# A change to a kernel

A Trainium2 kernel in Tile for eight cores. Each change is traced through the code before it is run; then its result is given, and at the end why.

## The inputs

From the reference program:

~~~python
D_MODEL = 1024
BATCH = 1
SEQ = 512
DEPTH = 1
LRU_WIDTH = 1024
LRU_HEADS = 16
LRU_HEAD_DIM = LRU_WIDTH // LRU_HEADS
LRU_CONV = 4
LRU_C = 8.0
HYENA_WIDTH = 1024
HYENA_ORDER = 2
HYENA_CONV = 3
FILTER_EMB = 33
FILTER_BANDS = (FILTER_EMB - 1) // 2
FILTER_HIDDEN = 64
DECAY_FAST = 0.3
DECAY_SLOW = 1.5
DECAY_TARGET = 1e-2
N_BRANCHES = 2
IN_COLS = 2 * LRU_WIDTH + (HYENA_ORDER + 1) * HYENA_WIDTH + N_BRANCHES * D_MODEL
N_EXPERTS = 16
CAPACITY_FACTOR = 2
D_FF_EXPERT = 2 * D_MODEL
EPS = 1e-6
kernel_name = "hybrid_rglru_hyena_ecmoe_encoder"
~~~

The reference program's inputs, by name, type and shape, before any split over the cores:

~~~text
x: bfloat16 [1, 512, 1024]
g_mix: bfloat16 [1, 1024]
w_in: bfloat16 [1, 1024, 7168]
conv_a_w: bfloat16 [1, 4, 1024]
conv_a_b: bfloat16 [1, 1024]
lru_w_r: bfloat16 [1, 2, 16, 64, 64]
lru_b_r: bfloat16 [1, 2, 1024]
lru_w_i: bfloat16 [1, 2, 16, 64, 64]
lru_b_i: bfloat16 [1, 2, 1024]
lru_lambda: bfloat16 [1, 2, 1024]
w_a_out: bfloat16 [1, 1024, 1024]
conv_b_w: bfloat16 [1, 3, 3072]
conv_b_b: bfloat16 [1, 3072]
filt_w1: bfloat16 [1, 33, 64]
filt_b1: bfloat16 [1, 64]
filt_w2: bfloat16 [1, 64, 64]
filt_b2: bfloat16 [1, 64]
filt_w3: bfloat16 [1, 64, 4096]
filt_freq: bfloat16 [1, 2, 64]
filt_bias: bfloat16 [1, 2, 1024]
w_b_out: bfloat16 [1, 1024, 1024]
w_o: bfloat16 [1, 1024, 1024]
g_ffn: bfloat16 [1, 1024]
w_router: bfloat16 [1, 1024, 16]
w_gate: bfloat16 [1, 16, 1024, 2048]
w_up: bfloat16 [1, 16, 1024, 2048]
w_down: bfloat16 [1, 16, 2048, 1024]
g_final: bfloat16 [1024]
~~~

## The kernel

This version passes the check below. Parts that the changes do not touch are left out, as marked.

~~~python
import math
import ml_dtypes
import numpy as np
import concourse.bass as bass
from concourse.libnrt import ArmIdentity, get_dma_mask_from_physical
from concourse import mybir
ALL = ("core_a", "core_b", "hbm")
BF = mybir.dt.bfloat16
FH = mybir.dt.float16
F32 = mybir.dt.float32
ACT = mybir.ActivationFunctionType
ALU = mybir.AluOpType
AX = mybir.AxisListType
EPS = 1e-6
SQ = 8.0
CONTIG = "R (a b) f -> S (R a) b f"
GROUPS = [list(range(8))]
XS = 64.0
DEPTH = 5
def input_shard_spec():
    return {
        "conv_a_w": (None, None, ALL),
        "conv_a_b": (None, ALL),
        "lru_w_r": (None, None, ALL, None, None),
        "lru_b_r": (None, None, ALL),
        "lru_w_i": (None, None, ALL, None, None),
        "lru_b_i": (None, None, ALL),
        "lru_lambda": (None, None, ALL),
        "filt_bias": (None, None, ALL),
        "w_a_out": (None, None, ALL),
        "w_b_out": (None, None, ALL),
        "w_o": (None, None, ALL),
        "w_gate": (None, ALL, None, None),
        "w_up": (None, ALL, None, None),
        "w_down": (None, ALL, None, None),
    }
def _consts():
    n = np.arange(512)
    ph = 2.0 * np.pi * (((2 * n[:, None] + 1) * (2 * n[None, :] + 1)) % 4096) / 4096.0
    dft = np.cos(ph).reshape(4, 128, 512).transpose(1, 0, 2).reshape(128, 2048).astype(np.float16)
    ident = np.eye(128).astype(np.float16)
    identx = (np.eye(128) * XS).astype(np.float16)
    identb = np.eye(128).astype(ml_dtypes.bfloat16)
    tri = (np.arange(128)[:, None] < np.arange(128)[None, :]).astype(np.float16)
    al = (np.pi * (2 * n + 1) / 2048.0).reshape(4, 128).T
    t = n.reshape(4, 128).T
    sgn = np.where(np.arange(128) % 2 == 0, 1.0, -1.0)[:, None]
    cf = np.concatenate(
        [np.cos(al) / 32.0, np.sin(al) / 32.0, -np.sin(al) / 32.0, -t / 511.0, sgn], 1
    ).astype(np.float32)
    cf2 = np.concatenate([np.eye(128), np.tile(np.arange(64)[None, :], (128, 1)), np.arange(128)[:, None] % 64], 1).astype(np.float32)
    tt = np.linspace(0.0, 1.0, 512)
    w = 2.0 * math.pi / 512 * n
    f = np.linspace(1e-4, 15, 16)
    z = np.concatenate([tt[:, None], np.cos(w[:, None] * f), -np.sin(w[:, None] * f)], 1)
    z = np.ascontiguousarray(np.concatenate([z, np.ones((512, 1))], 1).T).astype(np.float32)
    dl = np.abs(np.linspace(math.log(1e-2) / 1.5, math.log(1e-2) / 0.3, 1024)).astype(np.float32)
    dcy = np.concatenate([-tt[:, None] * dl[None, :], -(tt + 1.0 / 511)[:, None] * dl[None, :]], 0)
    dcy = np.exp(dcy).reshape(2, 4, 128, 8, 128).transpose(3, 2, 0, 1, 4).reshape(1024, 1024).astype(np.float16)
    return dict(
        dec=dcy, dft=dft, ident=ident, identb=identb, tri=tri, cf=cf, cf2=cf2, z=z, identx=identx
    )
def kernel(tc, ins, outs):
    nc = tc.nc
    out = outs[0]
    cd = {k: nc.inline_tensor(a, name=f"cst_{k}") for k, a in _consts().items()}
    pid = nc.sync.partition_id()
    pidv = nc.vector.partition_id()
    with (
        tc.sbuf_pool(name="big", bufs=1) as bigp,
        tc.sbuf_pool(name="cst", bufs=1) as cp,
        tc.psum_pool(name="ps", bufs=8) as pp,
    ):
        def ps(shape=(128, 512), dt=F32):
            return pp.tile(list(shape), dt, name="ps")
        def big(kb, shape, dt, name):
            return bigp.tile(list(shape), dt, name=name, offset=int(kb * 1024))
        def sm(shape, dt, name):
            return cp.tile(list(shape), dt, name=name)
        S, A, P = nc.sync, nc.scalar, nc.gpsimd
        V, T = nc.vector, nc.tensor
        ET = mybir.EngineType
        with tc.manual_schedule(engines={ET.PE, ET.Activation, ET.DVE, ET.Pool, ET.SP}):
            x_sb = big(0, [128, 4, 1024], BF, "x_sb")
            xv = ins["x"][0].rearrange("(t p) d -> p t d", p=128)
            ident = sm([128, 128], FH, "ident")
            identb = sm([128, 128], BF, "identb")
            zt = big(30, [34, 512], F32, "zt")
            w1b = sm([34, 64], BF, "w1b")
            w2b = sm([65, 64], BF, "w2b")
            fqb = sm([65, 2, 64], BF, "fqb")
            prA = sm([16, 128], BF, "prA")
            prB = sm([32, 128], BF, "prB")
            cf = sm([128, 17], F32, "cf")
            pre = sm([128, 1], F32, "pre")
            zero = sm([128, 512], FH, "zero")
            tri = sm([128, 128], FH, "tri")
            identx = sm([128, 128], FH, "identx")
            iota = sm([128, 64], FH, "iota")
            cf2 = sm([128, 193], F32, "cf2")
            gfin = sm([128, 2, 64], BF, "gfin")
            nhalf = sm([128, 4], F32, "nhalf")
            V.memset(pre[:], 0.0)
            V.memset(zero[:], 0.0)
            V.memset(prA[:], 0.0)
            V.memset(prB[:], 0.0)
            w_in = big(16, [128, 7, 8, 128], BF, "w_in")
            wv = ins["w_in"][0].rearrange("(k p) (g c) -> p k g c", p=128, c=1024)
            def load_win(g):
                S.dma_start(out=w_in[:, g], in_=wv[:, :, g, bass.ds(pid * 128, 128)])
            own = lambda ap3: ap3[:, :, bass.ds(pid * 128, 128)]
            def warm(n):
                d = ps()
                for _ in range(n):
                    T.matmul(d[:], zero[:, 0:128], zero[:], start=True, stop=True)
# ... lines 116 to 122 left out
            A.dma_start(out=w2b[0:64, :], in_=ins["filt_w2"][0])
            nc.scalar.activation(pre[:], pre[:], ACT.Sin)
            P.dma_start(out=fqb[:], in_=ins["filt_freq"][0:1].broadcast_to([65, 2, 64]))
            P.dma_start(out=w1b[0:33, :], in_=ins["filt_w1"][0])
# ... lines 127 to 135 left out
            S.dma_start(
                out=prB[9:18, :],
                in_=ins["conv_b_w"][0].rearrange("k (g c) -> (k g) c", c=1024)[:, bass.ds(pid * 128, 128)],
            )
            S.dma_start(
                out=prB[18:21, :],
                in_=ins["conv_b_b"][0].rearrange("(g c) -> g c", g=3)[:, bass.ds(pid * 128, 128)],
            )
            load_win(2)
# ... lines 145 to 151 left out
            dec = big(44, [128, 2, 4, 128], FH, "dec")
            S.dma_start(out=dec[:].rearrange("p d t c -> p (d t c)"), in_=cd["dec"][bass.ds(pid * 128, 128), :])
            dft = big(32, [128, 2, 4, 512], FH, "dft")
            S.dma_start(out=dft[:, 0].rearrange("p b c -> p (b c)"), in_=cd["dft"][:, :])
# ... lines 156 to 161 left out
            for tl, nm in ((wb, "w_b_out"), (wa, "w_a_out"), (wo, "w_o")):
                S.dma_start(out=tl[:], in_=ins[nm][0].rearrange("(p k) c -> p k c", p=128))
            S.dma_start(out=wr[:], in_=ins["w_router"][0, bass.ds(pid * 128, 128), :])
            S.dma_start(
                out=gfin[:],
                in_=ins["g_final"].rearrange("(h d) -> h d", h=2)[None, :, bass.ds(pid * 64, 64)].broadcast_to(
                    [128, 2, 64]
                ),
            )
            MAGIC = 12582912.0
# ... lines 172 to 175 left out
            def reduce_arg(l, mps):
                V.tensor_scalar(mv[l][:], mps[:], MAGIC, MAGIC, op0=ALU.add, op1=ALU.subtract)
                V.tensor_tensor(mu[l][:], mps[:], mv[l][:], op=ALU.subtract)
            warm(9)
# ... lines 180 to 193 left out
            )
            V.tensor_scalar(rs[:], ss[:], 1.0 / 1024, EPS, op0=ALU.mult, op1=ALU.add)
            P.tensor_tensor(rs[:], rs[:], nhalf[:], op=ALU.pow)
            for gi, nm in enumerate(("lru_w_r", "lru_w_i")):
# ... lines 198 to 203 left out
            V.scalar_tensor_tensor(w2[:], w2b[:], 1.0 / (2.0 * math.pi), fqb[:, 1], op0=ALU.mult, op1=ALU.mult)
            nc.scalar.activation(h1[0:64, :], mu[0][:], ACT.Sin, scale=6.283185)
            V.tensor_copy(pca[:], p_ps[:])
            tps = [ps((128, 2, 512), FH) for _ in range(4)]
# ... lines 208 to 219 left out
            for k in range(8):
                if k in (2, 5, 7):
                    nc.scalar.activation(xnT[:, k, :], tps[k // 2][:, k % 2], ACT.Copy, scale=pca[:, k : k + 1])
                else:
                    V.tensor_scalar(xnT[:, k, :], tps[k // 2][:, k % 2], pca[:, k : k + 1], None, op0=ALU.mult)
                if k == 1:
                    V.tensor_scalar(mv[1][:], mp1[:], MAGIC, MAGIC, op0=ALU.add, op1=ALU.subtract)
                if k == 4:
                    V.tensor_tensor(mu[1][:], mp1[:], mv[1][:], op=ALU.subtract)
                if k == 5:
                    nc.scalar.activation(h2[:, 0:512], mu[1][:], ACT.Sin, scale=6.283185)
            V.tensor_copy(pc[:], pb_ps[:])
            hs = sm([128, 2], F32, "hs")
            hs2 = sm([128, 2], F32, "hs2")
            nc.scalar.activation(hs[:], pca[:, 8:10], ACT.Softplus, scale=-1.0)
            axp = sm([128, 515], FH, "axp")
            P.memset(axp[:, 0:2], 0.0)
# ... lines 237 to 249 left out
            def proj(g):
                p = ps()
                for k in range(8):
                    T.matmul(p[:], w_in[:, g, k, :], xnT[:, k, :], start=(k == 0), stop=(k == 7))
                return p
            def convb_mm(i):
                p = ps()
                for k in range(3):
                    T.matmul(p[:], dg[:, 4 + 3 * k + i, :], hyp[:, i, k : k + 512], start=(k == 0), stop=(k == 2))
                return p
            def convb_out(i, p, dst):
                if i == 0:
                    nc.scalar.activation(dst, p[:], ACT.Identity, bias=pc[:, 18:19])
                else:
                    nc.scalar.activation(dst, p[:], ACT.Identity, bias=cb16[:, i : i + 1], scale=1.0 / 16)
            w3v = w3b[:].rearrange("h (n d) c -> h d n c", n=2)
            pq = big(48, [128, 2, 4, 256], FH, "pq")
            def fmm(t):
                fps = ps()
                fv = fps[:].rearrange("p (d n c) -> p d n c", d=2, n=2)
                for d in range(2):
                    T.matmul(fv[:, d], h2[:, t * 128 + d : t * 128 + d + 128], w3v[:, d], start=True, stop=True)
                return fv
            def fdve(t, fv):
                hd = big(52 + 2 * (t % 2), [128, 2, 2, 128], FH, "hd")
                V.tensor_tensor(hd[:], fv, dec[:, :, t, None, :].broadcast_to([128, 2, 2, 128]), op=ALU.mult)
                hdf = hd[:].rearrange("p d n c -> p d (n c)")
                if t == 0:
                    V.tensor_tensor(hdf[0:1, 0], hdf[0:1, 0], fb[:], op=ALU.add)
                V.tensor_tensor(pq[:, 0, t, :], hdf[:, 0], hdf[:, 1], op=ALU.add)
                V.tensor_tensor(pq[:, 1, t, :], hdf[:, 1], hdf[:, 0], op=ALU.subtract)
            def s_half(t):
                V.tensor_scalar(dft[:, 1, t, :], dft[:, 0, t, ::-1], cf[:, 16:17], None, op0=ALU.mult)
# ... lines 283 to 311 left out
            for k in range(4):
                T.matmul(p[:], dg[:, k, :], axp[:, k : k + 512], start=(k == 0), stop=(k == 3))
            nc.scalar.activation(xa[:], p[:], ACT.Identity, bias=pc[:, 4:5])
            kre = big(68, [128, 4, 256], FH, "kre")
            kim = big(70, [128, 4, 256], FH, "kim")
            def spec(f):
                kp = ps()
                for a in range(2):
                    for t in range(4):
                        T.matmul(
                            kp[:, a * 256 : a * 256 + 256],
                            dft[:, a, t, f * 128 : f * 128 + 128],
                            pq[:, a, t, :],
                            start=(t == 0),
                            stop=(t == 3),
                        )
                return kp
            def rot(f, kp):
                k1 = big(92 + 2 * (f % 2), [128, 512], F32, "k1")
                nc.scalar.activation(k1[:, 0:256], kp[:, 0:256], ACT.Copy, scale=cf[:, f : f + 1])
                nc.scalar.activation(k1[:, 256:512], kp[:, 0:256], ACT.Copy, scale=cf[:, 4 + f : 5 + f])
                V.scalar_tensor_tensor(
                    kre[:, f, :], kp[:, 256:512], cf[:, 8 + f : 9 + f], k1[:, 0:256], op0=ALU.mult, op1=ALU.add
                )
                V.scalar_tensor_tensor(
                    kim[:, f, :], kp[:, 256:512], cf[:, f : f + 1], k1[:, 256:512], op0=ALU.mult, op1=ALU.add
                )
            def tr_z(zc):
                tps = ps((128, 512), FH)
                for t in range(4):
                    T.transpose(tps[:, t * 128 : t * 128 + 128], zc[:, t * 128 : t * 128 + 128], ident[:])
                zT = big(85, [128, 512], FH, "zT")
                V.tensor_copy(zT[:], tps[:])
                return zT
# ... lines 346 to 358 left out
            def fwd_out(hf, up_):
                u16 = big(88 + hf, [128, 2, 2, 128], FH, "u16")
                nc.scalar.copy(u16[:].rearrange("p a f c -> p (a f c)"), up_[:])
                return u16
            def spec_mul(n, hf, u16):
                kr = kre[:, None, 2 * hf : 2 * hf + 2, n * 128 : n * 128 + 128].broadcast_to([128, 2, 2, 128])
                ki = kim[:, None, 2 * hf : 2 * hf + 2, n * 128 : n * 128 + 128].broadcast_to([128, 2, 2, 128])
                ta = big(52 + hf, [128, 2, 2, 128], FH, "ta")
                tb = big(54 + hf, [128, 2, 2, 128], FH, "tb")
                y2 = big(90 + hf, [128, 2, 2, 128], FH, "y2")
                V.tensor_tensor(ta[:], u16[:], kr, op=ALU.mult)
                V.tensor_tensor(tb[:], u16[:, ::-1], ki, op=ALU.mult)
                V.tensor_tensor(y2[:, 0], ta[:, 0], tb[:, 0], op=ALU.add)
                V.tensor_tensor(y2[:, 1], ta[:, 1], tb[:, 1], op=ALU.subtract)
                return y2
            def inv(yp, hf, y2):
                for a in range(2):
                    for f in range(2):
                        T.matmul(
                            yp[:],
                            y2[:, a, f, :],
                            dft[:, a, 2 * hf + f, :],
                            start=(hf == 0 and a == 0 and f == 0),
                            stop=(hf == 1 and a == 1 and f == 1),
                        )
            aa = big(56, [128, 2, 512], F32, "aa")
# ... lines 385 to 388 left out
            def gate_mm(d, gi):
                gp = ps()
                T.matmul(gp[:], lw[:, d, gi, :], xa[:], start=True, stop=True)
                return gp
            def gate_out(gp, d, gi):
                nc.scalar.activation(
                    (aa, ti)[gi][:, d, :], gp[:], ACT.Tanh, scale=0.5, bias=hb[:, 2 * gi + d : 2 * gi + d + 1]
                )
            zT = tr_z(z0)
# ... lines 398 to 424 left out
            for d in range(2):
                nc.scalar.activation(
                    om[:, d, :], aa[:, d, :], ACT.Exp, scale=hs2[:, d : d + 1], bias=hs2[:, d : d + 1]
                )
            V.tensor_scalar(ti[:], ti[:], 1.0, None, op0=ALU.add)
            z1 = big(81, [128, 512], FH, "z1")
            V.tensor_tensor(z1[:], yp[:], gx[:, 0, :], op=ALU.mult)
# ... lines 432 to 434 left out
            for d in range(2):
                nc.scalar.activation(
                    aa[:, d, :], aa[:, d, :], ACT.Exp, scale=hs[:, d : d + 1], bias=hs[:, d : d + 1]
                )
            V.tensor_scalar(om[:], om[:], 1.0, None, op0=ALU.min)
            u0 = fwd(0, zT)
            u1 = fwd(1, zT)
            nc.scalar.copy(hyp[:, 2, 1:513], pp4[:])
            nc.scalar.activation(om16[:], om[:], ACT.Sqrt, scale=-0.25 / 256, bias=quart[:])
            V.memset(om16[:, 0, 0:1], 0.5 / 16)
            V.memset(om16[:, 1, 511:512], 0.5 / 16)
# ... lines 446 to 449 left out
            V.tensor_tensor(ti[:], ti[:], om16[:], op=ALU.mult)
            V.tensor_tensor_scan(hsc[:, 0, :], aa[:, 0, :], ti[:, 0, :], 0.0, op0=ALU.mult, op1=ALU.add)
            y2a = spec_mul(1, 0, u16a)
            y2b = spec_mul(1, 1, u16b)
            convb_out(2, p, gx[:, 1, :])
            nc.scalar.activation(gel[:], pp1[:], ACT.Gelu_apprx_tanh)
            V.tensor_tensor_scan(
                hsc[:, 1, ::-1], aa[:, 1, ::-1], ti[:, 1, ::-1], 0.0, op0=ALU.mult, op1=ALU.add
            )
            pp5 = proj(5)
# ... lines 460 to 462 left out
            ua = big(83, [128, 512], FH, "ua")
            V.tensor_tensor(ua[:], hsc[:, 0, :], hsc[:, 1, :], op=ALU.add)
            V.tensor_tensor(ua[:], ua[:], gel[:], op=ALU.mult)
            ub = big(82, [128, 512], FH, "ub")
            ub_done = V.scalar_tensor_tensor(
                ub[:], yp[:], 1.0 / XS, gx[:, 1, :], op0=ALU.mult, op1=ALU.mult
            )
            nc.scalar.activation(gab[:, 0, :], pp5[:], ACT.Tanh, scale=0.5)
            pp6 = proj(6)
            nc.scalar.activation(gab[:, 1, :], pp6[:], ACT.Tanh, scale=0.5)
            V.tensor_scalar(gab[:], gab[:], 0.5, 0.5, op0=ALU.mult, op1=ALU.add)
            xo = sm([128, 4, 128], FH, "xo")
            xoT = sm([128, 512], FH, "xoT")
            V.tensor_scalar(xo[:], x_sb[:, :, bass.ds(pidv * 128, 128)], 1.0 / XS, None, op0=ALU.mult)
            tps = ps((128, 512), FH)
            for t in range(4):
# ... lines 479 to 491 left out
            V.tensor_scalar(wrf[:], wr[:], pg[:, bass.ds(pidv, 1)], None, op0=ALU.mult)
        def allgather_at(cc, sem, dst, src, pat="R p f -> S p R f"):
            sizes = {"b": 8} if "b" in pat else None
            return cc.remote_dma_broadcast_einops(dst, src, remote_sem=sem, repeat=pat, sizes=sizes)
        def allgather(dst, src, pat="R p f -> S p R f"):
            with tc.collective(replica_groups=GROUPS, shared_outs=[dst], sems=1) as cc:
                inc = allgather_at(cc, cc.sems[0], dst, src, pat)
                cc.wait_inc(cc.sems[0], inc, acquire=[dst])
        uaall = big(19 * 8, [128, 8, 512], FH, "uaall")
        uball = big(20 * 8, [128, 8, 512], FH, "uball")
# ... lines 502 to 511 left out
        def dep(d, on, why):
            tc.add_manual_dep(
                d.ins,
                on.ins.name,
                mybir.DependencyInfo(mybir.DependencyClass.Sync, mybir.DependencyReason.DATA),
                reason=why,
            )
        def load_q(n, after=None):
# ... lines 520 to 535 left out
                    dep(d, after, "keep the queues free for an exchange")
                if len(inflight) >= DEPTH:
                    dep(d, inflight[-DEPTH], "bound the weights in flight")
                inflight.append(d)
        load_q(32)
        with tc.collective(replica_groups=GROUPS, shared_outs=[uaall[:], uball[:]], sems=2) as cc:
            inc_a = allgather_at(cc, cc.sems[0], uaall[:], ua[:], CONTIG)
            inc_b = allgather_at(cc, cc.sems[1], uball[:], ub[:], CONTIG)
            cc.wait_inc(cc.sems[0], inc_a, acquire=[uaall[:]])
            cc.wait_inc(cc.sems[1], inc_b, acquire=[uball[:]])
        load_q(8, ub_done)
        mg = big(87, [128, 512], FH, "mg")
        def mix(w, g):
            yps = ps()
            for k in range(8):
                T.matmul(yps[:], w[:, k, :], g[:, k, :], start=(k == 0), stop=(k == 7))
            return yps
        def warm_on(src, n):
            d = ps()
            for _ in range(n):
                T.matmul(d[:], src[:, 0:128], src[:], start=True, stop=True)
        m1 = big(88, [128, 512], F32, "t1")
        m2 = big(90, [128, 512], F32, "t2")
        ya = mix(wa, uaall)
        V.scalar_tensor_tensor(m1[:], ya[:], 16.0 / XS, gab[:, 0, :], op0=ALU.mult, op1=ALU.mult)
        warm_on(ub, 1)
        yb = mix(wb, uball)
        V.tensor_tensor(m2[:], yb[:], gab[:, 1, :], op=ALU.mult)
        mg_done = V.tensor_tensor(mg[:], m1[:], m2[:], op=ALU.add)
        mgall = big(8, [128, 8, 512], FH, "mgall")
        allgather(mgall[:], mg[:], CONTIG)
        load_q(7, mg_done)
        warm_on(mg, 12)
        x1T = big(80, [128, 512], F32, "x1T")
        sqT = big(82, [128, 512], FH, "sqT")
        onesh = sm([128, 1], FH, "onesh")
        V.memset(onesh[:], 1.0)
        lg = sm([128, 68], F32, "lg")
        x1s = big(84, [128, 512], FH, "x1s")
        with tc.manual_schedule(engines={ET.PE}):
            xT = ps()
            for k in range(8):
                T.matmul(xT[:], wo[:, k, :], mgall[:, k, :], start=(k == 0), stop=False)
            T.matmul(xT[:], ident[:], xoT[:], start=False, stop=True)
            V.tensor_copy(x1T[:], xT[:])
            nc.scalar.activation(sqT[:], xT[:], ACT.Square, scale=SQ)
            xs = ps()
            lp = ps((128, 68))
            for t in range(4):
                o = xs[:, t * 128 : t * 128 + 128]
                for k in range(8):
                    T.matmul(o, mgall[:, k, t * 128 : t * 128 + 128], wo[:, k, :], start=(k == 0), stop=False)
                T.matmul(o, ident[:], xo[:, t, :], start=False, stop=True)
                if t == 0:
                    for q in range(4):
                        T.matmul(
                            lp[:, q * 17 : q * 17 + 16], x1T[:, q * 128 : q * 128 + 128], wrf[:], start=True, stop=True
                        )
                    for q in range(4):
                        T.matmul(
                            lp[:, q * 17 + 16 : q * 17 + 17], sqT[:, q * 128 : q * 128 + 128], onesh[:],
                            start=True, stop=True,
                        )
        lg_done = V.tensor_copy(lg[:], lp[:])
        lgall = big(85, [128, 8, 68], F32, "lgall")
        nc.scalar.copy(x1s[:], xs[:])
        x1all = big(24, [128, 8, 512], FH, "x1all")
        with tc.collective(replica_groups=GROUPS, shared_outs=[lgall[:], x1all[:]], sems=2) as cc:
            inc_a = allgather_at(cc, cc.sems[0], lgall[:], lg[:])
            inc_b = allgather_at(cc, cc.sems[1], x1all[:], x1s[:])
            cc.wait_inc(cc.sems[0], inc_a, acquire=[lgall[:]])
            cc.wait_inc(cc.sems[1], inc_b, acquire=[x1all[:]])
        load_q(21, lg_done)
        warm_on(x1s, 6)
        L = sm([128, 4, 17], F32, "L")
        V.tensor_reduce(
            L[:].rearrange("p t e -> p (t e)"), lgall[:].rearrange("p r f -> p f r"), axis=AX.X, op=ALU.add
        )
        rstd = sm([128, 4], F32, "rstd")
        V.tensor_scalar(rstd[:], L[:, :, 16], 1.0 / (1024 * SQ * SQ), EPS / (XS * XS), op0=ALU.mult, op1=ALU.add)
        P.tensor_tensor(rstd[:], rstd[:], nhalf[:], op=ALU.pow)
        lr = sm([128, 4, 16], F32, "lr")
        mx = sm([128, 4], F32, "mx")
        V.tensor_reduce(mx[:], L[:, :, 0:16], axis=AX.X, op=ALU.max)
        V.tensor_tensor(lr[:], L[:, :, 0:16], mx[:, :, None].broadcast_to([128, 4, 16]), op=ALU.subtract)
        V.tensor_tensor(lr[:], lr[:], rstd[:, :, None].broadcast_to([128, 4, 16]), op=ALU.mult)
        nc.scalar.activation(lr[:], lr[:], ACT.Exp)
        V.tensor_reduce(mx[:], lr[:], axis=AX.X, op=ALU.add)
        V.reciprocal(mx[:], mx[:])
        af = sm([128, 4, 2], F32, "af")
        V.tensor_tensor(
            af[:], lr[:, :, bass.ds(pidv * 2, 2)], mx[:, :, None].broadcast_to([128, 4, 2]), op=ALU.mult
        )
        bsb = [big(88 + 2 * e, [128, 512], F32, "bsb%d" % e) for e in range(2)]
        gt = [big(72 + 4 * e, [128, 4, 512], FH, "gt%d" % e) for e in range(2)]
        eq = [big(80 + e, [128, 4, 128], FH, "eq%d" % e) for e in range(2)]
        oh = [sm([128, 4, 64], FH, "oh%d" % e) for e in range(2)]
        xe = [sm([128, 8, 64], FH, "xe%d" % e) for e in range(2)]
        hT = sm([128, 2, 16, 64], BF, "hT")
        cnt = sm([128, 4, 2], F32, "cnt")
        cv = sm([128, 4, 4], FH, "cv")
        cvT = sm([4, 512], FH, "cvT")
        cvall = sm([48, 512], FH, "cvall")
        xr = sm([128, 2, 4, 64], FH, "xr")
        xb = x1all[:].rearrange("p r (t b c) -> p r b t c", t=4, b=2)
        def bcast(e):
            b = ps()
            for t in range(4):
                T.matmul(
                    b[:, t * 128 : t * 128 + 128],
                    af[:, t, e : e + 1].broadcast_to([128, 128]),
                    cf2[:, 0:128],
                    start=True,
                    stop=True,
                )
            return b
        def beats(e, js):
            for j in js:
                a = af[:, j, e : e + 1]
                if j > 0:
                    V.tensor_scalar(gt[e][:, j, 0 : 128 * j], bsb[e][:, 0 : 128 * j], a, None, op0=ALU.is_lt)
                if j < 3:
                    n1 = 128 * (j + 1)
                    V.tensor_scalar(gt[e][:, j, n1:], bsb[e][:, n1:], a, None, op0=ALU.is_le)
        def signs(e):
            for j in range(4):
                nc.scalar.activation(
                    eq[e][:, j], bsb[e][:, 128 * j : 128 * j + 128], ACT.Sign, scale=-1.0, bias=af[:, j, e : e + 1]
                )
        def diag(e):
            V.tensor_tensor(eq[e][:], eq[e][:], tri[:, None, :].broadcast_to([128, 4, 128]), op=ALU.add)
            V.tensor_scalar(eq[e][:], eq[e][:], 0.0, None, op0=ALU.is_gt)
        def count(e):
            cps = ps((128, 4))
            for t in range(4):
                others = [j for j in range(4) if j != t]
                for j in others:
                    T.matmul(
                        cps[:, t : t + 1], gt[e][:, j, t * 128 : t * 128 + 128], onesh[:],
                        start=(j == others[0]), stop=False,
                    )
                T.matmul(cps[:, t : t + 1], eq[e][:, t, :], onesh[:], start=False, stop=True)
            return cps
        def onehot(e, cps):
            V.tensor_copy(cnt[:, :, e], cps[:])
            for t in range(4):
                V.tensor_scalar(
                    oh[e][:, t, :], iota[:], cnt[:, t, e : e + 1], rstd[:, t : t + 1],
                    op0=ALU.is_equal, op1=ALU.mult,
                )
        def gather(e):
            gs = []
            for hf in range(2):
                g = ps((128, 256))
                for r4 in range(4):
                    for t in range(4):
                        T.matmul(
                            g[:, r4 * 64 : r4 * 64 + 64],
                            x1all[:, hf * 4 + r4, t * 128 : t * 128 + 128],
                            oh[e][:, t, :],
                            start=(t == 0),
                            stop=(t == 3),
                        )
                gs.append(g)
            return gs
        def evac(e, gs):
            for hf in range(2):
                V.tensor_tensor(
                    xe[e][:, 4 * hf : 4 * hf + 4, :],
                    gs[hf][:].rearrange("p (r c) -> p r c", r=4),
                    pg[:, 4 * hf : 4 * hf + 4, None].broadcast_to([128, 4, 64]),
                    op=ALU.mult,
                )
        def gate_up(e, j):
            pts = []
            for kind in ("g", "u"):
                pt = ps((128, 256))
                w = chunks[(kind, e, j)]
                for f in range(4):
                    for k in range(8):
                        T.matmul(
                            pt[:, f * 64 : f * 64 + 64], w[:, k, f * 128 : f * 128 + 128], xe[e][:, k, :],
                            start=(k == 0), stop=(k == 7),
                        )
                pts.append(pt)
            sg = big(92 + j % 2, [128, 256], F32, "sg")
            nc.scalar.activation(sg[:], pts[0][:], ACT.Silu)
            return sg, pts[1]
        def hidden(e, j, sg, up_):
            V.tensor_tensor(
                hT[:, e, 4 * j : 4 * j + 4, :].rearrange("p f c -> p (f c)"), sg[:], up_[:], op=ALU.mult
            )
        def combine_mm(r):
            rows = []
            for base in (0, 32):
                b = ps()
                for e in range(2):
                    k = base + 2 * r + e
                    T.matmul(
                        b[e * 64 : e * 64 + 64, :],
                        ident[base : base + 16, k : k + 1].broadcast_to([16, 64]),
                        cvall[base : base + 16, :],
                        start=True,
                        stop=True,
                    )
                rows.append(b)
            return rows
        def combine_weights(r, rows):
            gate = big(94 + r % 2, [128, 512], FH, "gate")
            nc.scalar.copy(gate[:], rows[1][:])
            V.scalar_tensor_tensor(
                pall[:, r, :], rows[0][:], cf2[:, 192:193], gate[:], op0=ALU.is_equal, op1=ALU.mult
            )
        with tc.manual_schedule(engines={ET.PE, ET.DVE, ET.Activation}):
            b0 = bcast(0)
            nc.scalar.copy(bsb[0][:], b0[:])
            b1 = bcast(1)
            warm_on(x1s, 7)
            signs(0)
            nc.scalar.copy(bsb[1][:], b1[:])
            beats(0, range(4))
            diag(0)
            c0 = count(0)
            signs(1)
            beats(1, (0, 1))
            onehot(0, c0)
            warm_on(x1s, 3)
            g0 = gather(0)
            beats(1, (2,))
            evac(0, g0)
            beats(1, (3,))
            diag(1)
            load_q(28)
            s0 = gate_up(0, 0)
            c1 = count(1)
            onehot(1, c1)
            hidden(0, 0, *s0)
            s1 = gate_up(0, 1)
            g1 = gather(1)
            for h in range(2):
                V.tensor_copy(
                    xr[:, h],
                    xb[:, bass.ds(4 * h + ((pidv & 6) >> 1), 1), bass.ds(pidv & 1, 1)].rearrange(
                        "p r b t c -> p (r b t) c"
                    ),
                )
            V.tensor_copy(cv[:, :, 0:2], cnt[:])
            V.tensor_copy(cv[:, :, 2:4], af[:])
            hidden(0, 1, *s1)
            evac(1, g1)
            tps = ps((4, 512), FH)
            for t in range(4):
                T.transpose(tps[:, t * 128 : t * 128 + 128], cv[:, t, :], ident[:])
            nc.scalar.copy(cvT[:], tps[:])
            with tc.collective(replica_groups=GROUPS, shared_outs=[cvall[:]], sems=2) as cc:
                incs = [
                    allgather_at(
                        cc, cc.sems[q], cvall[32 * q : 32 * q + 16], cvT[2 * q : 2 * q + 2], "R p f -> S (R p) f"
                    )
                    for q in range(2)
                ]
                for q in range(2):
                    cc.wait_inc(cc.sems[q], incs[q], acquire=[cvall[32 * q : 32 * q + 16]])
            for j in (2, 3):
                hidden(0, j, *gate_up(0, j))
            pall = big(24, [128, 8, 512], FH, "pall")
            for j in range(4):
                sj = gate_up(1, j)
                rows = [combine_mm(r) for r in (2 * j, 2 * j + 1)]
                hidden(1, j, *sj)
                for r in (0, 1):
                    combine_weights(2 * j + r, rows[r])
        ye = big(78, [128, 1024], BF, "ye")
        yeall = sm([128, 2, 8, 64], BF, "yeall")
        yo = sm([128, 264], F32, "yo")
        yoh = yo[:, 0:256].bitcast(FH)
        st = yo[:, 256:264].rearrange("p (h t) -> p h t", h=2)
        yoall = big(56, [128, 8, 264], F32, "yoall")
        yout = big(80, [128, 4, 1024], BF, "yout")
        epsb = sm([128, 1], F32, "epsb")
        V.memset(epsb[:], EPS / (XS * XS))
        fo = []
        for h in range(2):
            fs = []
            for a in range(2):
                f = ps((128, 128))
                T.matmul(
                    f[:], identx[:], xr[:, h, 2 * a : 2 * a + 2].rearrange("p t c -> p (t c)"), start=True, stop=False
                )
                fs.append(f)
            fo.append(fs)
        dm = ps()
        def filler(n):
            for _ in range(n):
                T.matmul(dm[:], zero[:, 0:128], zero[:], start=True, stop=True)
        def down(yps, h, q, e, jj, c0=0, cw=512):
            T.matmul(
                yps[e * 64 : e * 64 + 64, 0:cw],
                hT[:, e, 8 * q + jj, :],
                chunks[("d", e, h, q)][:, jj, c0 : c0 + cw],
                start=(q == 0 and jj == 0),
                stop=(q == 1 and jj == 7),
            )
        def combine(h):
            for a in range(2):
                f = fo[h][a]
                for t in (2 * a, 2 * a + 1):
                    for r in range(8):
                        T.matmul(
                            f[:, (t % 2) * 64 : (t % 2) * 64 + 64],
                            pall[:, r, t * 128 : t * 128 + 128],
                            yeall[:, h, r, :],
                            start=False,
                            stop=(t % 2 == 1 and r == 7),
                        )
                sq = big(88 + 2 * h + a, [128, 128], FH, "sq")
                nc.scalar.activation(sq[:], f[:], ACT.Square, scale=1.0 / XS)
                if h == 0 and a == 0:
                    nc.scalar.activation(pre[:], sq[:, 0:1], ACT.Sqrt, scale=0.0, bias=epsb[:, 0:1])
                V.scalar_tensor_tensor(
                    yoh[:, 256 * h + 128 * a : 256 * h + 128 * a + 128].rearrange("p (t c) -> p t c", t=2),
                    f[:].rearrange("p (t c) -> p t c", t=2),
                    1.0 / XS,
                    gfin[:, h, None, :].broadcast_to([128, 2, 64]),
                    op0=ALU.mult,
                    op1=ALU.mult,
                )
                V.tensor_reduce(
                    st[:, h, 2 * a : 2 * a + 2], sq[:].rearrange("p (t c) -> p t c", t=2), axis=AX.X, op=ALU.add
                )
        with tc.manual_schedule(engines={ET.PE}):
            y0 = ps()
            for q in range(2):
                for jj in range(8):
                    for e in range(2):
                        down(y0, 0, q, e, jj)
            V.tensor_copy(ye[:, 0:512], y0[:])
            ya, yb = ps((128, 256)), ps((128, 256))
            for jj in range(8):
                for y, c0 in ((ya, 0), (yb, 256)):
                    for e in range(2):
                        down(y, 1, 0, e, jj, c0, 256)
            for jj in range(6):
                for y, c0 in ((ya, 0), (yb, 256)):
                    for e in range(2):
                        down(y, 1, 1, e, jj, c0, 256)
            filler(2)
            for y, c0 in ((ya, 0), (yb, 256)):
                for jj in (6, 7):
                    for e in range(2):
                        down(y, 1, 1, e, jj, c0, 256)
            nc.scalar.copy(ye[:, 512:768], ya[:])
            V.tensor_copy(ye[:, 768:1024], yb[:])
            with tc.collective(replica_groups=GROUPS, shared_outs=[yeall[:]], sems=2) as cc:
                incs = [
                    cc.remote_dma_broadcast_einops(
                        yeall[:, h], ye[:, 512 * h : 512 * h + 512], remote_sem=cc.sems[h],
                        rearrange="R p (S f) -> S p R f", sizes={"f": 64},
                    )
                    for h in range(2)
                ]
                for h in range(2):
                    cc.wait_inc(cc.sems[h], incs[h], acquire=[yeall[:, h]])
            filler(2)
            combine(0)
            filler(2)
            combine(1)
        P.memset(yoall[:], 0.0)
        with tc.collective(replica_groups=GROUPS, shared_outs=[yoall[:]], sems=1) as cc:
            for arm in tc.SwitchCoreId([ET.Pool], n=128):
                rank = arm.logical % 8
                me = int(arm) % 128
                root = next(
                    k for k in range(128) if ArmIdentity(k, n=128).logical == arm.logical - rank
                )
                to = ArmIdentity(root, n=128).pa
                cc.remote_dma(
                    yoall[:, rank, :],
                    yo[:],
                    remote_sem=cc.sems[0],
                    pid=to.pnc,
                    routing_id=to.rid,
                    dma_engine_mask=get_dma_mask_from_physical(me, root),
                )
                if rank == 0:
                    peers = [k for k in range(128) if ArmIdentity(k, n=128).logical // 8 == arm.logical // 8]
                    total = sum(bin(get_dma_mask_from_physical(k, root)).count("1") for k in peers)
                    cc.wait_inc(cc.sems[0], total, acquire=[yoall[:]])
        fr = sm([128, 4], F32, "fr")
        V.tensor_reduce(
            fr[:],
            yoall[:, :, 256:264].rearrange("p r (h t) -> p t r h", h=2),
            axis=AX.XY,
            op=ALU.add,
        )
        nc.scalar.activation(fr[:], fr[:], ACT.Sqrt, scale=1.0 / 1024, bias=epsb[:, 0:1])
        V.reciprocal(fr[:], fr[:])
        for t in range(4):
            V.tensor_scalar(
                yout[:, t].rearrange("p (h r c) -> p r h c", h=2, r=8),
                yoall[:, :, 0:256].bitcast(FH).rearrange("p r (h t c) -> p r h t c", h=2, t=4)[:, :, :, t],
                fr[:, t : t + 1],
                None,
                op0=ALU.mult,
            )
            (S, A)[t % 2].dma_start(out=out[0].rearrange("(t p) d -> p t d", p=128)[:, t], in_=yout[:, t])
~~~

## The check

Each version is built for the chip and then run in the instruction-level simulator with its race detector on. The run must end, and the outputs must be finite and agree with the reference within bounds. A version can fail by a data race, a semaphore race, a deadlock, NaN or inf, wrong values, a read of memory that it has not written, or a refusal by the build. The simulator fills memory that was never written with NaN and refuses most reads of bytes that still belong to an earlier tile. Tile gives a tile its slot at its first write; tiles of one tag take their slots in the order in which the code first writes them, while other ready work may be reordered; a deadlock over slots is found when the kernel is built.

## Change 1, to the kernel above

~~~diff
--- before.py
+++ after.py
@@ -2,7 +2,6 @@
 import ml_dtypes
 import numpy as np
 import concourse.bass as bass
-from concourse.libnrt import ArmIdentity, get_dma_mask_from_physical
 from concourse import mybir
 ALL = ("core_a", "core_b", "hbm")
 BF = mybir.dt.bfloat16
@@ -638,6 +637,8 @@
         cvall = sm([48, 512], FH, "cvall")
         xr = sm([128, 2, 4, 64], FH, "xr")
         xb = x1all[:].rearrange("p r (t b c) -> p r b t c", t=4, b=2)
+        epsb = sm([128, 1], F32, "epsb")
+        V.memset(epsb[:], EPS / (XS * XS))
         def bcast(e):
             b = ps()
             for t in range(4):
@@ -740,9 +741,11 @@
                     )
                 rows.append(b)
             return rows
+        gate_last = []
         def combine_weights(r, rows):
             gate = big(94 + r % 2, [128, 512], FH, "gate")
             nc.scalar.copy(gate[:], rows[1][:])
+            gate_last[:] = [gate]
             V.scalar_tensor_tensor(
                 pall[:, r, :], rows[0][:], cf2[:, 192:193], gate[:], op0=ALU.is_equal, op1=ALU.mult
             )
@@ -805,15 +808,12 @@
                 hidden(1, j, *sj)
                 for r in (0, 1):
                     combine_weights(2 * j + r, rows[r])
+            nc.scalar.activation(pre[:], gate_last[0][:, 0:1], ACT.Sqrt, scale=0.0, bias=epsb[:, 0:1])
         ye = big(78, [128, 1024], BF, "ye")
         yeall = sm([128, 2, 8, 64], BF, "yeall")
-        yo = sm([128, 264], F32, "yo")
-        yoh = yo[:, 0:256].bitcast(FH)
-        st = yo[:, 256:264].rearrange("p (h t) -> p h t", h=2)
-        yoall = big(56, [128, 8, 264], F32, "yoall")
+        yo = [[sm([128, 66], F32, "yo%d%d" % (h, a)) for a in range(2)] for h in range(2)]
+        yoall = [[big(56 + 4 * h + 2.25 * a, [128, 8, 66], F32, "yoall%d%d" % (h, a)) for a in range(2)] for h in range(2)]
         yout = big(80, [128, 4, 1024], BF, "yout")
-        epsb = sm([128, 1], F32, "epsb")
-        V.memset(epsb[:], EPS / (XS * XS))
         fo = []
         for h in range(2):
             fs = []
@@ -850,10 +850,8 @@
                         )
                 sq = big(88 + 2 * h + a, [128, 128], FH, "sq")
                 nc.scalar.activation(sq[:], f[:], ACT.Square, scale=1.0 / XS)
-                if h == 0 and a == 0:
-                    nc.scalar.activation(pre[:], sq[:, 0:1], ACT.Sqrt, scale=0.0, bias=epsb[:, 0:1])
                 V.scalar_tensor_tensor(
-                    yoh[:, 256 * h + 128 * a : 256 * h + 128 * a + 128].rearrange("p (t c) -> p t c", t=2),
+                    yo[h][a][:, 0:64].bitcast(FH).rearrange("p (t c) -> p t c", t=2),
                     f[:].rearrange("p (t c) -> p t c", t=2),
                     1.0 / XS,
                     gfin[:, h, None, :].broadcast_to([128, 2, 64]),
@@ -861,7 +859,7 @@
                     op1=ALU.mult,
                 )
                 V.tensor_reduce(
-                    st[:, h, 2 * a : 2 * a + 2], sq[:].rearrange("p (t c) -> p t c", t=2), axis=AX.X, op=ALU.add
+                    yo[h][a][:, 64:66], sq[:].rearrange("p (t c) -> p t c", t=2), axis=AX.X, op=ALU.add
                 )
         with tc.manual_schedule(engines={ET.PE}):
             y0 = ps()
@@ -900,42 +898,32 @@
             combine(0)
             filler(2)
             combine(1)
-        P.memset(yoall[:], 0.0)
-        with tc.collective(replica_groups=GROUPS, shared_outs=[yoall[:]], sems=1) as cc:
-            for arm in tc.SwitchCoreId([ET.Pool], n=128):
-                rank = arm.logical % 8
-                me = int(arm) % 128
-                root = next(
-                    k for k in range(128) if ArmIdentity(k, n=128).logical == arm.logical - rank
-                )
-                to = ArmIdentity(root, n=128).pa
-                cc.remote_dma(
-                    yoall[:, rank, :],
-                    yo[:],
-                    remote_sem=cc.sems[0],
-                    pid=to.pnc,
-                    routing_id=to.rid,
-                    dma_engine_mask=get_dma_mask_from_physical(me, root),
-                )
-                if rank == 0:
-                    peers = [k for k in range(128) if ArmIdentity(k, n=128).logical // 8 == arm.logical // 8]
-                    total = sum(bin(get_dma_mask_from_physical(k, root)).count("1") for k in peers)
-                    cc.wait_inc(cc.sems[0], total, acquire=[yoall[:]])
-        fr = sm([128, 4], F32, "fr")
-        V.tensor_reduce(
-            fr[:],
-            yoall[:, :, 256:264].rearrange("p r (h t) -> p t r h", h=2),
-            axis=AX.XY,
-            op=ALU.add,
-        )
-        nc.scalar.activation(fr[:], fr[:], ACT.Sqrt, scale=1.0 / 1024, bias=epsb[:, 0:1])
-        V.reciprocal(fr[:], fr[:])
-        for t in range(4):
-            V.tensor_scalar(
-                yout[:, t].rearrange("p (h r c) -> p r h c", h=2, r=8),
-                yoall[:, :, 0:256].bitcast(FH).rearrange("p r (h t c) -> p r h t c", h=2, t=4)[:, :, :, t],
-                fr[:, t : t + 1],
-                None,
-                op0=ALU.mult,
-            )
-            (S, A)[t % 2].dma_start(out=out[0].rearrange("(t p) d -> p t d", p=128)[:, t], in_=yout[:, t])
+        flat = [yoall[h][a][:] for h in range(2) for a in range(2)]
+        with tc.collective(replica_groups=GROUPS, shared_outs=flat, sems=4) as cc:
+            incs = [
+                allgather_at(cc, cc.sems[2 * h + a], yoall[h][a][:], yo[h][a][:]) for h in range(2) for a in range(2)
+            ]
+            for i in range(4):
+                cc.wait_inc(cc.sems[i], incs[i], acquire=[flat[i]])
+        for a in range(2):
+            fr = sm([128, 2], F32, "fr%d" % a)
+            f2 = sm([128, 2, 2], F32, "f2%d" % a)
+            for h in range(2):
+                V.tensor_reduce(
+                    f2[:, h], yoall[h][a][:, :, 64:66].rearrange("p r t -> p t r"), axis=AX.X, op=ALU.add
+                )
+            V.tensor_tensor(fr[:], f2[:, 0], f2[:, 1], op=ALU.add)
+            nc.scalar.activation(fr[:], fr[:], ACT.Sqrt, scale=1.0 / 1024, bias=epsb[:, 0:1])
+            V.reciprocal(fr[:], fr[:])
+            for t in range(2):
+                for h in range(2):
+                    V.tensor_scalar(
+                        yout[:, 2 * a + t, 512 * h : 512 * h + 512].rearrange("p (r c) -> p r c", r=8),
+                        yoall[h][a][:, :, 0:64].bitcast(FH).rearrange("p r (t c) -> p r t c", t=2)[:, :, t],
+                        fr[:, t : t + 1],
+                        None,
+                        op0=ALU.mult,
+                    )
+                (S, A)[t % 2].dma_start(
+                    out=out[0].rearrange("(t p) d -> p t d", p=128)[:, 2 * a + t], in_=yout[:, 2 * a + t]
+                )
~~~

### Trace

1. The diff, hunk by hunk.
 - The `ArmIdentity` import goes.
 - `epsb` and its memset move up before `bcast`.
 - `combine_weights` records its latest `gate` tile in `gate_last`.
 - The Sqrt preload on `pre` moves from `combine` to after the last combine weight and reads `gate_last[0][:, 0:1]`.
 - `yo` becomes four [128, 66] F32 tiles. `yoall` becomes four [128, 8, 66] F32 tiles in `big`, at `56 + 4 * h + 2.25 * a` KiB.
 - `combine` writes `yo[h][a][:, 0:64]` as FH and `yo[h][a][:, 64:66]`.
 - The Pool memset and the send to one root become one collective with four broadcasts, `sems=4`, and four waits.
 - The tail runs per `a`, with `fr0/fr1`, `f20/f21`, eight `tensor_scalar` writes and four output DMAs.

2. Import. Both uses of `ArmIdentity` and both of `get_dma_mask_from_physical` are in the deleted `SwitchCoreId` block. No printed line uses them afterwards.

3. `epsb`. `V.memset(epsb[:], EPS / (XS * XS))` comes before the manual block whose last line reads it as a bias. The other readers are the two tail Sqrt calls. Every read follows the write under the same name, so this closes.

4. Preload. Is the `gate` tile still live when the new activation reads it? The calls run r = 0..7, and `gate_last[:] = [gate]` after r = 7 holds the tile at 94 + 1 = 95 KiB. It was written by `nc.scalar.copy(gate[:], rows[1][:])` on the same engine. Its reader by the Vector engine for `pall[:, 7]` does not destroy it, and no further `gate` tile is made. The dependence of ACT on ACT is tracked by Tile. With `scale=0.0` the input only has to be finite: it is the copy of a matmul over `cvall` and `ident`, as in the passing code. The value is sqrt(epsb), and `pre` has no later printed reader. It closes.

5. `yo` shapes. `yo[h][a][:, 0:64].bitcast(FH)` gives 128 half words, viewed as `p t c` with t = 2, c = 64, equal to the shape of `f` and of `gfin[:, h, None, :]` broadcast. The sums take columns 64 and 65, two F32 values for two tiles t. All 66 columns are written before the send. Each tile is 264 bytes; four make 1056 bytes, the same as the old 264 F32 values. `f2` adds two tiles of 16 bytes and `fr` becomes two of 8, so growth is small.

6. Collective pattern. `"R p f -> S p R f"` takes [128, 66] into [128, 8, 66], the same form as `lg` into `lgall` with 68. Each core receives all eight ranks, so every byte of each `yoall` tile is written and the removed zeroing is not needed for that. Four semaphores, indices 2h + a = 0, 1, 2, 3; `incs[i]` and `flat[i]` follow the same order h, then a. One broadcast per semaphore, so no two streams fill one count. The DMA page of the Trainium skill warns that two transfers in flight on one semaphore can meet a wait early; here they are kept apart.

7. Addresses of the `yoall` tiles. A tile holds 8 * 66 * 4 = 2112 bytes per partition. `big` uses `int(kb * 1024)`.
 - h=0, a=0: 56 KiB = 57344, end 59456.
 - h=0, a=1: 58.25 KiB = 59648, end 61760.
 - h=1, a=0: 60 KiB = 61440, end 63552.
 - h=1, a=1: 62.25 KiB = 63744, end 65856.
 
 Do the tiles stay apart? The first and second are separated by 192 bytes, and so are the third and fourth. The second ends at 61760 but the third begins at 61440, so `yoall01` and `yoall10` share bytes 61440 to 61759, 320 bytes on every partition. In `yoall01` those are the last 80 of 528 F32 elements: elements 448 to 527, the end of rank 6 and all of rank 7. In `yoall10` they are elements 0 to 79, all of rank 0 and the start of rank 1.

8. Consequence of the overlap. The tiles are separate in name, and `big` has one slot at each fixed offset. `yoall10` may take its bytes only when `yoall01` is released, which needs every accessor of `yoall01` to be done. Those accessors include the a = 1 `tensor_reduce` and the two a = 1, h = 0 `tensor_scalar` reads in the tail. They read data acquired by `cc.wait_inc(cc.sems[1], ...)`, inside the collective.
 That same collective names `yoall10` in `shared_outs=flat` and issues its broadcast with index 2 before any of the four waits. So the collective needs `yoall10` placed, placing needs the readers of `yoall01` finished, and these readers need the collective's wait. The cycle has no exit on any schedule: reordering ready work cannot run the reads of `yoall01` before its arrival.

9. Could it appear as another failure instead? If the pool did place both tiles, rank data of the two would be written over each other without order, a race. But Tile tracks the slot by tile, and slots with a cycle are reported at the build, before any simulated access.

10. Rest of the region. The old single tile ended at 57344 + 8448 = 65792; the new end is 65856, 64 bytes further. What `load_q` places near 64 KiB is left out, so nothing is claimed about it. `aa`, at 56 to 60 KiB, has its last printed use in the scans, long before.

11. Tail. For a = 0, `f2[:, h]` is [128, 2] reduced over r through `p r t -> p t r`; `fr` sums both halves. `yout[:, 2 * a + t, 512 * h : 512 * h + 512]` viewed as r = 8, c = 64 matches `[:, :, t]` of `p r t c`. For a = 1, t = 1, the row is 3. Both halves are written before each output DMA, and the operands are SBUF only. The indexing is sound.

12. Weighing. Imports, preload, semaphores, shapes and tail arithmetic hold. The deciding place is the 4 KiB step in h, against 2.25 KiB plus 2112 bytes for the a pair: 320 bytes overlap between two tiles that must both be live across one collective. The forecast is a slot deadlock found when the kernel is built; a race or a read of another tile's bytes is the less likely form.

Verdict before the run: it deadlocks (chance of passing: 4 in 100).

### Result

The version deadlocked.

~~~text
concourse.bass_interp.DeadlockException: Deadlock detected!
Tile yoall10_1820 (needed by I-2029, InstRemoteDMABroadcastHostgenTriggerAnt from kernel.py::902) is waiting for a slot of tag 'offset=61440 bytes=2112 bufs=1 align_bytes=32' of pool 'big' (bufs=1); live tiles on the bytes of that tag's free slots: yoall01_1819.
If tiles on the same bytes must be live at the same time, give one of them other bytes, for example with offset= or a larger ring window.
Core 0, ins I-2031, InstRemoteDMABroadcastHostgenTriggerAnt from kernel.py::494 deadlocked waiting for instruction I-2029, InstRemoteDMABroadcastHostgenTriggerAnt from kernel.py::902 to complete in instruction I-2031
Core 0, ins I-2032, InstRemoteDMABroadcastHostgenTriggerAnt from kernel.py::494 deadlocked waiting for instruction I-2029, InstRemoteDMABroadcastHostgenTriggerAnt from kernel.py::902 to complete in instruction I-2032
Core 0, ins I-2032, InstRemoteDMABroadcastHostgenTriggerAnt from kernel.py::494 deadlocked waiting for instruction I-2031, InstRemoteDMABroadcastHostgenTriggerAnt from kernel.py::494 to start in instruction I-2032
Core 0, ins I-2033, InstRemoteDMABroadcastHostgenTriggerAnt from kernel.py::494 deadlocked waiting for instruction I-2032, InstRemoteDMABroadcastHostgenTriggerAnt from kernel.py::494 to start in instruction I-2033
Core 0, ins I-2035, InstRemoteWaitInc from kernel.py::907 deadlocked waiting for instruction I-2031, InstRemoteDMABroadcastHostgenTriggerAnt from kernel.py::494 to complete in instruction I-
~~~

## Trying a fix

Steps 7 and 8 found this fault: `yoall10_1820`, 2112 bytes at offset 61440, waits for live `yoall01_1819`, holding I-2029. The log's last line is cut. The repair needs disjoint tiles; steps of 4.125 and 2.0625 KiB pack them within the old tile's bytes.

~~~diff
--- before.py
+++ after.py
@@ -813,5 +813,5 @@
         yeall = sm([128, 2, 8, 64], BF, "yeall")
         yo = [[sm([128, 66], F32, "yo%d%d" % (h, a)) for a in range(2)] for h in range(2)]
-        yoall = [[big(56 + 4 * h + 2.25 * a, [128, 8, 66], F32, "yoall%d%d" % (h, a)) for a in range(2)] for h in range(2)]
+        yoall = [[big(56 + 4.125 * h + 2.0625 * a, [128, 8, 66], F32, "yoall%d%d" % (h, a)) for a in range(2)] for h in range(2)]
         yout = big(80, [128, 4, 1024], BF, "yout")
         fo = []
~~~

The starts become 57344, 59456, 61568 and 63680, all multiples of 32, and each tile ends where the next begins. The last ends at 65792, exactly as the old tile did, so no new bytes are taken. The remaining risk is a fault in the four broadcasts or the moved preload that the deadlock hid; their shapes, counts and order of use look sound, so a pass is likely. Chance of passing: 88 in 100.

The patched version passed the check.

The run confirms that the four tiles fit in the old tile's bytes and that no second fault was hidden behind the deadlock; it did not use a chip. The patch cures the fault: the tiles are disjoint, and the four outputs, the four semaphores and the four broadcasts in one collective are all kept. It gives up only the gaps between tiles. No other printed place needs mending.

## Why change 1 failed

The rule comes from the message's advice: tiles on the same bytes cannot be live together, and here both are outputs of one collective. The later tile, `yoall10`, waits for the release of `yoall01`, which comes only after the tail's reads of it. Those reads wait for arrivals in that same collective, and the messages show its broadcasts held behind I-2029, which needs `yoall10` placed.

The earlier passing kernel had one `yoall` tile of 8448 bytes, so no two outputs could collide.

The build stops while the instructions are being ordered, so no program exists and nothing reaches a chip.

The trace in hindsight. Steps 7 and 8 decided it, and both hold.

Step 2 is false in one count: "Both uses of `ArmIdentity`" should be three (in `root`, in `to`, in `peers`); the two mask calls are right, and the conclusion that no printed use remains stands.

The result settles the doubt of step 9: the overlap shows as a slot deadlock, not as a race. Step 10 left open what `load_q` places near 64 KiB, since those lines are left out. The patched version ends at 65792, as the old tile did, so its pass does not test the 64 bytes beyond that.

To carry over. When one tile is split into several at computed offsets, compute every start and end in bytes for all index pairs, including the last tile of one row against the first of the next. Do this above all when the tiles are outputs of one collective and so must be live together.
